# A change to a kernel

A Trainium2 kernel in raw Bass. Each change is traced through the code before it is run; then its result is given, and at the end why.

## The inputs

From the reference program:

~~~python
D_MODEL = 1024
BATCH = 1
SEQ = 256
DEPTH = 2
N_MIXERS = 2
HEAD_DIM = 64
N_HEADS = D_MODEL // HEAD_DIM
N_RWKV = (DEPTH + 1) // 2
N_MOBA = DEPTH // 2
DECAY_LORA = max(32, int(round(1.8 * D_MODEL ** 0.5 / 32)) * 32)
AAA_LORA = max(32, int(round(1.8 * D_MODEL ** 0.5 / 32)) * 32)
GATE_LORA = max(32, int(round(0.6 * D_MODEL ** 0.8 / 32)) * 32)
GN_EPS = HEAD_DIM * 1e-5
MOBA_BLOCK = 256
MOBA_TOPK = 3
Q_CHUNK = 128
ROPE_THETA = 10000.0
D_FF = -(-8 * D_MODEL // (3 * 256)) * 256
ALPHA = (2 * DEPTH) ** 0.25
BETA = (8 * DEPTH) ** -0.25
LN_EPS = 1e-5
DEPTH_2 = 1
N_MEM = 256
D_MIX = D_MODEL
ML_HEADS = 4
ML_DH = D_MIX // 2 // ML_HEADS
ML_W = ML_HEADS * ML_DH
ML_CHUNK = 64
CONV_W = 4
FX_HEADS = 8
FX_DH = (D_MIX - ML_W) // FX_HEADS
FX_W = FX_HEADS * FX_DH
Q_BLOCK = 128
X_HEADS = 4
X_DH = D_MODEL // X_HEADS
D_FF_2 = 4 * D_MODEL
EPS = 1e-6
IN_SIZES = (2 * ML_W, ML_W, ML_W, ML_HEADS, ML_HEADS, FX_W, FX_W, FX_W, FX_HEADS)
def setup_inputs(seed=0):
    out = dict(first_inputs(seed))
    for name, value in second_inputs(seed + 1).items():
        if name != "x":
            out[name + "_2"] = value
    return out
def setup_inputs(seed=0):
    import zlib
    import numpy as np
    out = dict(_drawn_inputs(seed))
    spreads = {}
    factors = {'rwkv_w1': 7.351,
     'rwkv_w2': 7.217,
     'rwkv_a0': 5.047,
     'rwkv_k_k': 7.266,
     'rwkv_k_a': 4.284,
     'rwkv_gn_g': 4.895,
     'rwkv_gn_b': 7.794,
     'ml_conv_b_2': 8.0,
     'ml_b_i_2': 64.0,
     'ml_b_f_2': 31.176,
     'fx_b_f_2': 26.648,
     'ln_x_2': 5.053,
     'ln_mem_2': 3.577}
    for name, (base, spread) in spreads.items():
        noise = np.random.default_rng([zlib.crc32(name.encode()), seed]).standard_normal(out[name].shape)
        drawn = base * np.exp(spread * noise) if base else spread * noise
        out[name] = __import__('jax').numpy.asarray(drawn.astype(out[name].dtype))
    for name, factor in factors.items():
        out[name] = (out[name] * factor).astype(out[name].dtype)
    return out
~~~

## The kernel

This version passes the check below. Parts that the changes do not touch are left out, as marked.

~~~python
from contextlib import ExitStack
import numpy as np
import concourse.bass as bass
from concourse import mybir
F32 = mybir.dt.float32
F32R = mybir.dt.float32r
ALU = mybir.AluOpType
ACT = mybir.ActivationFunctionType
AX_X = mybir.AxisListType.X
P = 128
T = 256
TT = T // P
# ... lines 13 to 29 left out
HB = 64
NL = 6
def constants():
# ... lines 33 to 35 left out
    c["ident"] = i == j
# ... lines 37 to 39 left out
    ih, jh = i % HB, np.arange(HB)[None, :]
    for n in range(NL):
        s = 1 << n
        c[f"level{n}"] = (ih // (2 * s) == jh // (2 * s)) & (ih // s < jh // s)
# ... lines 44 to 104 left out
CONST_SETS = {
    "base": ["ident", "causal"],
    "rwkv": ["headones", "strict", "incl"] + [f"level{n}" for n in range(NL)] + ["ident_h", "reset", "headsel"],
# ... lines 108 to 110 left out
    at, out = 0, {}
# ... lines 112 to 123 left out
def build(nc, d, out, upto=99):
    plan, first = weight_plan()
    n_slabs = len(plan)
    with ExitStack() as ctx:
# ... lines 128 to 131 left out
        ps = ctx.enter_context(nc.psum_tensor("ps", [P, 8, 512], F32))
# ... lines 133 to 151 left out
        ident = base_c[:, 0:P]
        causal = base_c[:, P:4 * P]
        with ExitStack() as a_rw:
# ... lines 155 to 176 left out
            with ExitStack() as a:
                dd_m = [sb(f"dd_{n}", [P, TT, 2, 4, HB], where=a) for n in ("a", "b")]
                nt_m, w_m = (sb(n, [P, TT, 4, HB], where=a) for n in ("nt_m", "w_m"))
                off_m = [sb(f"off_{n}", [HB, TT, 4, HB], where=a) for n in ("a", "b")]
# ... lines 181 to 352 left out
        def level_banks(t, at):
            return ps[:, 2 + 2 * t:4 + 2 * t, 2 * HB * at:2 * HB * at + 2 * HB].rearrange("p b (h c) -> p b h c", h=2)
        def by_bank(ap):
            return ap.rearrange("p (b h) c -> p b h c", b=2)
# ... lines 357 to 490 left out
        def _(act):
# ... lines 492 to 655 left out
            def chain_step(g, k):
                z = chain_bank(g, k)
                low, high = slice(0, HB), slice(HB, P)
# ... lines 659 to 679 left out
            def take_near(g):
                n = side_at(g, S_NT)
                act.wait_ge(side_ready, n + 1)
                nc.scalar.copy(nt_m[:, :, :, :].rearrange("p t h c -> p (t h c)"), ps[:, side_bank(n), :]).then_inc(side_act, 1)
            def take_turned(g, slot, t):
                act.wait_ge(inv_taken[t], SLOTS * g + slot + 1)
                nc.scalar.copy(by_bank(dd_m[g % 2][:, t, 1]), level_banks(t, 1)).then_inc(turned_taken[t], 1)
# ... lines 687 to 1182 left out
        def _(dve):
# ... lines 1184 to 1259 left out
                    dve.wait_ge(mix_lo_done, 4)
                V.tensor_tensor_scan(flat(cum), rc("reset"), flat(sw[:, k4, :]), 0.0, ALU.mult, ALU.add).then_inc(cum_ready, 1)
            def modified_k(g):
                dve.wait_ge(k_scale_ready, g + 1)
                V.tensor_tensor(kmod[:, :, :], kmod[:, :, :], k_fm[:, 4 * g:4 * g + 4, :], ALU.mult).then_inc(kmod_ready, 1)
            def normalized_k(g, m):
                at = slice(4 * g + 2 * m, 4 * g + 2 * m + 2)
                dve.wait_ge(norm_taken, g + 1)
                link(V.tensor_scalar(norm_k[:, at, :], norm_k[:, at, :], 1e-12, None, ALU.max))
                link(V.reciprocal(norm_k[:, at, :], norm_k[:, at, :]))
                V.scalar_tensor_tensor(kk[:, at, :], k_fm[:, at, :], pcol("rwkv_k_k", 2 * g + m), norm_k[:, at, :],
                                       ALU.mult, ALU.mult).then_inc(kk_ready, 1)
            def a_tilde(g):
                k4 = slice(4 * g, 4 * g + 4)
                dve.wait_ge(exp_done, g + 1)
                dve.wait_ge(kk_ready, 2 * g + 2)
                dve.wait_ge(kmod_ready, g + 1)
                V.scalar_tensor_tensor(k_fm[:, k4, 0], kk[:, k4, 0], -1.0, first_decay[:, :], ALU.mult, ALU.mult)
                V.scalar_tensor_tensor(k_fm[:, k4, 1:P], kk[:, k4, 1:P], -1.0, e_pos[:, :, 0:P - 1],
                                       ALU.mult, ALU.mult).then_inc(a_ready, 1)
            def y_mean(g):
                dve.wait_ge(chain_taken, chain_at(g, C_Y1) + 1)
                link(V.tensor_reduce(ymean[:, :], y_sb[:, :, :], AX_X, ALU.add))
                V.tensor_scalar(ymean[:, :], ymean[:, :], 1.0 / HD, None, ALU.mult).then_inc(ymean_ready, 1)
            def y_variance(g):
                dve.wait_ge(ysq_ready, g + 1)
                V.tensor_reduce(yvar[:, :], y_sq[:, :, :], AX_X, ALU.add).then_inc(yvar_ready, 1)
            def mix_out_low(g, k=S_YT):
                wait_side(dve, side_at(g, k))
                f = slice(0, T) if g < 3 else tok(int(k == S_YU))
                V.tensor_tensor(mix_lo[:, 2 * g:2 * g + 2, f], (y_fm if g < 3 else y_last_fm)[:, :, f], mix_hi[:, 2 * g:2 * g + 2, f].bitcast(F32),
                                ALU.subtract).then_inc(rwkv_lo_done, 1)
            def last_statistics(t):
                at = slice(4 * t, 4 * t + 4)
                y, mean, y2 = y_last[:, at, :], last_mean[:, at], y_last_sq[:, at, :]
                dve.wait_ge(chain_taken, chain_at(3, (C_Y0, C_Y1)[t]) + 1)
                link(V.tensor_reduce(mean, y, AX_X, ALU.add))
                link(V.scalar_tensor_tensor(y, along(mean, HD), -1.0 / HD, y, ALU.mult, ALU.add))
                link(V.tensor_tensor(y2, y, y, ALU.mult))
                V.tensor_reduce(last_var[:, at], y2, AX_X, ALU.add).then_inc(yvar_ready, 1)
            def last_outputs(t):
                at = slice(4 * t, 4 * t + 4)
                y = y_last[:, at, :]
                dve.wait_ge(ysd_ready, 1 + t)
                link(V.reciprocal(last_rs[:, at], last_sd[:, at]))
                link(V.tensor_tensor(y, y, along(last_rs[:, at], HD), ALU.mult))
                dve.wait_ge(bonus_ready, 1)
                flat2 = y.rearrange("p h c -> p (h c)")
                link(V.tensor_tensor(flat2, flat2, e_neg[:, 2 * t:2 * t + 2, :].rearrange("p a c -> p (a c)"), ALU.mult))
                V.tensor_tensor(flat2, flat2, e_pos[:, 2 * t:2 * t + 2, :].rearrange("p a c -> p (a c)"), ALU.add)\
                 .then_inc(y_ready, 1)
            def take_scores(g):
                dd = dd_m[g % 2]
                n = side_at(g, S_AB)
                dve.wait_ge(side_ready, n + 1)
                V.tensor_tensor(dd[:, :, 0, :, :], ps[:, side_bank(n), :].rearrange("p (t h c) -> p t h c", t=TT, h=4),
                                rc("level0").unsqueeze(1).unsqueeze(1).broadcast_to([P, TT, 4, HB]), ALU.mult).then_inc(side_dve, 1)
                wait_side(dve, n)
                for t in range(TT):
                    four = dd[:, t, 0, :, :]
                    V.tensor_tensor(four, four, over(rc("ident_h"), 4), ALU.add).then_inc(near_taken[t], 1)
            def take_pair(g, k):
                t, n = int(k in (S_BA1, S_KA1)), side_at(g, k)
                for q in range(2):
                    dve.wait_ge(side_ready, n + q + 1)
                    z = ps[:, side_bank(n + q), :].rearrange("p (h s c) -> p h s c", h=2, s=2)
                    at = slice(2 * q, 2 * q + 2)
                    if k in (S_BA0, S_BA1):
                        V.tensor_copy(off_m[g % 2][:, t, at, :], z[0:HB, :, 0, HB:P])
                        ins = V.tensor_tensor(rb[:, g % 2, t, at, :], z[:, :, 1, :], over(rc("incl"), 2), ALU.mult)
                    else:
                        flat2 = z.rearrange("p h s c -> p h (s c)")
                        ins = V.tensor_tensor(akrk_m[g % 2][:, t, at, :, :].rearrange("p h s c -> p h (s c)"), flat2,
                                              over(rc("strict", 0, 2 * P), 2), ALU.mult)
                    ins.then_inc(side_dve, 1)
            def take_half_level(g, slot):
                n, dd = slot // 2 + 1, dd_m[g % 2]
                for t in range(TT):
                    dve.wait_ge(inv_ready[t], SLOTS * g + slot + 1)
                    if slot % 2 == 0:
                        mask = rc(f"level{n}").unsqueeze(1).unsqueeze(1).broadcast_to([P, 2, 2, HB])
                        V.tensor_tensor(by_bank(w_m[:, t]), level_banks(t, 0), mask, ALU.mult).then_inc(inv_taken[t], 1)
                    else:
                        d = by_bank(dd[:, t, 0])
                        V.tensor_tensor(d, level_banks(t, 0), d, ALU.add).then_inc(inv_taken[t], 1)
            def gate_low(g):
                dve.wait_ge(gate_hi_done, g + 1)
                V.tensor_tensor(g2_lo[:, :], g2, g2_hi[:, :].bitcast(F32), ALU.subtract)
                low = g2b_s[2 * LORA_B:GB, :]
                V.tensor_tensor(low, g2b[2 * LORA_B:GB], low.bitcast(F32), ALU.subtract).then_inc(gate_lo_done, 1)
            def lo_quarter(i, q):
                at = slice(512 * q, 512 * q + 512)
                dve.wait_ge(hi_done, i + 1)
                ins = V.tensor_tensor(slab_lo(i)[:, at], w_raw[:, i % RAW, at], slab_hi(i)[:, at].bitcast(F32), ALU.subtract)
                if q == 3:
                    ins.then_inc(lo_done, 1)
            decays(0)
            for m in range(2):
                normalized_k(0, m)
            modified_k(0)
            lo(8)
            a_tilde(0)
            lo(9)
            for m in range(2):
                normalized_k(1, m)
            lo(10)
            take_scores(0)
            for m in range(2):
                normalized_k(2, m)
            for g in range(4):
                for slot in range(SLOTS):
                    if slot == SLOTS - 1 and g < 3:
                        take_scores(g + 1)
                    take_half_level(g, slot)
                    if g and slot == 4:
                        gate_low(g - 1)
                    if (g, slot - slot % 4) in LO_QUARTERS:
                        lo_quarter(LO_QUARTERS[g, slot - slot % 4], slot % 4)
                    if g == 0 and slot in (7, 8):
                        normalized_k(3, slot - 7)
                    elif (g, slot) == (1, 6):
                        dve.wait_ge(kk_ready, 8)
                    for n, k in side_steps(g, slot):
                        if k in PAIRS:
                            take_pair(n, k)
                    if g and slot == 5:
                        y_mean(g - 1)
                    elif slot == 5:
                        dve.wait_ge(sig_hi_done, 1)
                        V.tensor_tensor(sig_lo[:, :], sig_g, sig_hi[:, :].bitcast(F32), ALU.subtract)
                        V.tensor_tensor(sig_b[LORA_B:2 * LORA_B, :], sig_g2, sig_b[0:LORA_B, :].bitcast(F32), ALU.subtract)\
                         .then_inc(sig_lo_done, 1)
                    if slot == 4 and g > 1:
                        mix_out_low(g - 2)
                    if g < 3:
                        if slot == 0:
                            decays(g + 1)
                        elif slot == 1:
                            modified_k(g + 1)
                        elif slot == 4:
                            a_tilde(g + 1)
                    if g and slot == 8:
                        y_variance(g - 1)
            gate_low(3)
            lo(first["rwkv_o"] + WS)
            last_statistics(0)
            last_outputs(0)
            mix_out_low(2)
            last_statistics(1)
            mix_out_low(3)
            last_outputs(1)
            lo(first["rwkv_o"] + 1 + WS)
            mix_out_low(3, S_YU)
            def after(i, r=0, per=0):
                lo(refill(i), r, per)
            def add_product(src, scale, t, n, last_slab, product, base=0):
                if t and n:
                    dve.wait_ge(slab_done, last_slab + 1)
                else:
                    dve.wait_ge(bank_done, 3 * (product - 1) + 2 * t + n + 1)
                at = src[:, t, 512 * n:512 * n + 512]
                if product == 7:
                    return V.scalar_tensor_tensor(at, ps[:, base + 2 * t + n, :], rstd[:, t:t + 1], at, ALU.mult, ALU.add)
                return V.scalar_tensor_tensor(at, at, scale, ps[:, base + 2 * t + n, :], ALU.mult, ALU.add)
            def half_statistics(t, n):
                return V.bn_stats(stats[:, t, n, :], x_tm[:, t, 512 * n:512 * n + 512])
            def mean_variance(t):
# ... lines 1427 to 1659 left out
            V.tensor_tensor(sel[:, :], ident[:, 0:12], ident[:, 32:RS], ALU.add).then_inc(sel_set, 1)
# ... lines 1661 to 1737 left out
            def rows(u, n):
# ... lines 1739 to 1749 left out
            for j in range(4):
                rows(j, j)
# ... lines 1752 to 1776 left out
            rows(0, 4)
            after(memory_slab(1))
            rows(1, 5)
            rows(2, 6)
# ... lines 1781 to 1785 left out
            rows(3, 7)
# ... lines 1787 to 1801 left out
            rows(0, 8)
            after(memory_slab(4))
            rows(1, 9)
            out_low(O_FX, se_o, slice(4, 6))
            for b in range(2):
# ... lines 1807 to 1811 left out
                if b == 0:
                    rows(2, 10)
                out_low(O_FX + 1 + b, se_o, slice(2 * b, 2 * b + 2))
            rows(3, 11)
# ... lines 1816 to 1858 left out
        def _(pe):
# ... lines 1860 to 1913 left out
            mm = nc.tensor.matmul
            fence = chain(pe, pe_step)
            def warm(z, n):
                for _ in range(n):
                    mm(z[:, 0:P], ident, ident, start=True, stop=True)
            pe.wait_ge(blank_set, 1)
            pe.wait_ge(xt_loaded[0], 16)
            for _ in range(12):
                mm(ps[:, 7, 0:P], av[:, 0, :], av[:, 0, :], start=True, stop=True)
# ... lines 1923 to 1930 left out
            for k in range(KT):
                for n, w in enumerate((w1, a1)):
                    last = mm(ps[LORA * n:LORA * n + LORA, 4, 0:T], w[:, k, :], mixed[:, n, k, :], start=k == 0, stop=k == KT - 1)
# ... lines 1934 to 1945 left out
            def halves_of(h):
                return slice(HB * h, HB * h + HB)
            def side_step(g, k):
# ... lines 1949 to 1951 left out
                if k == S_BON:
                    pe.wait_ge(prep_ready, g + 1)
                    for t in range(TT):
                        for m in range(2):
                            last = mm(z[:, 4 * t + 2 * m:4 * t + 2 * m + 2], kk[:, 4 * g + 2 * m + t, :], rk_sel[:, 2 * g + m, :],
                                      start=True, stop=True)
                elif k == S_BK:
                    pe.wait_ge(prep_ready, g + 1)
                    for s, src in ((0, b_t), (1, k_t)):
                        for m in range(2):
                            last = nc.tensor.transpose(z[:, P * (2 * s + m):P * (2 * s + m) + P], src[:, 2 * m, :], ident)
                elif k == S_G:
                    pe.wait_ge(sig_lo_done, 1)
                    pe.wait_ge(gate_lo_done, g + 1)
                    for t in range(TT):
                        three(z[:, T * t:T * t + T], sig_hi[:, tok(t)], sig_lo[:, tok(t)], g2_hi[:, :], g2_lo[:, :], True, False)
                        last = mm(z[:, T * t:T * t + T], sig_b[:, tok(t)], g2b_s[:, :], start=False, stop=True)
                elif k in PAIRS:
                    t, src = int(k in (S_BA1, S_KA1)), b_t if k in (S_BA0, S_BA1) else k_t
                    both = (z, free_side(n + 1))
                    c0 = HB if k in (S_BA0, S_BA1) else 0
                    for m in range(2):
                        for q in range(2):
                            f = slice(HD * q, HD * q + HD)
                            last = mm(both[q][:, T * m + c0:T * m + T], src[f, 2 * m + t, :],
# ... lines 1977 to 1979 left out
                else:
                    pe.wait_ge(y_ready, g + 1 + (k == S_YU))
                    y2 = (y_sb if g < 3 else y_last)[:, :, :].rearrange("p (t h) c -> p t (h c)", t=TT)
                    for m in range(2):
                        for t in range(TT) if g < 3 else (int(k == S_YU),):
                            last = nc.tensor.transpose(z[:, T * m + P * t:T * m + P * t + P], y2[:, t, P * m:P * m + P], ident)
                last.then_inc(side_ready, 1)
            def decay_and_rate(g):
                both = [ps[:, n, :] for n in RATE_BANKS[g]]
                for m in range(2):
                    for q, z in enumerate(both):
                        f = slice(LORA * q, LORA * q + LORA)
                        last = mm(z[:, T * m:T * m + T], wa2[f, 256 * g + P * m:256 * g + P * m + P], lora_wa[f, :],
# ... lines 1993 to 1995 left out
            def key_norm(g):
                pe.wait_ge(kk2_ready, g + 1)
                mm(ps[:, NORM_BANK[g], :], rc("headones"), k_squared[:, 4 * g:4 * g + 4, :].rearrange("p a b -> p (a b)"),
                   start=True, stop=True).then_inc(norm_ready, 1)
            def near_scores(g):
# ... lines 2001 to 2005 left out
                for phase in range(2):
                    for t in range(TT):
                        for m in range(2):
                            for hf in range(2):
                                for z, q in ((ab, phase), (nt, 1 - phase)):
                                    f, s = slice(HD * q, HD * q + HD), 2 * q + m
                                    at = slice(256 * t + HB * s, 256 * t + HB * s + HB)
                                    b_h, a_h = b_t[f, 2 * m + t, halves_of(hf)], ar[f, 2 * g + m, t, 0, halves_of(hf)]
                                    if z is ab:
                                        ab_last = mm(z[halves_of(hf), at], b_h, a_h, start=True, stop=True)
                                    else:
                                        nt_last = mm(z[halves_of(hf), at], a_h, b_h, start=True, stop=True)
# ... lines 2018 to 2021 left out
            def from_state(g, part, z, last_of_half):
                for m in range(2):
# ... lines 2024 to 2027 left out
                    for f in (halves_of(0), halves_of(1)):
                        last = mm(z[f, P * m:P * m + P], ar[:, 2 * g + m, 1, part, f],
# ... lines 2030 to 2032 left out
            def chain_step(g, k):
                z = chain_bank(g, k)
                dd, rb_g, akrk_g, off_g = dd_m[g % 2], rb[:, g % 2], akrk_m[g % 2], off_m[g % 2]
                v = lambda t, h: v_tm[:, t, 256 * g + HD * h:256 * g + HD * h + HD]
                t = int(k in (C_U1, C_SA1, C_V1, C_SB1))
                both = (halves_of(0), halves_of(1))
                if k in (C_U0, C_U1):
                    for s, h in enumerate(HEADS):
                        for f in both:
                            last = mm(z[f, HD * h:HD * h + HD], akrk_g[:, t, s, 0, f], v(t, h), start=s == 0,
# ... lines 2043 to 2045 left out
                elif k in (C_SA0, C_SA1, C_SB0, C_SB1):
                    half = halves_of(int(k in (C_SB0, C_SB1)))
                    pe.wait_ge(chain_taken, chain_at(g, k))
                    pe.wait_ge(inv_taken[t], SLOTS * (g + 1))
                    for s, h in enumerate(HEADS):
                        last = mm(z[half, HD * h:HD * h + HD], dd[half, t, 0, s, :], u_m[half, HD * h:HD * h + HD],
                                  start=True, stop=True)
                elif k in (C_V0, C_V1):
                    pe.wait_ge(chain_taken, chain_at(g, k))
                    for s, h in enumerate(HEADS):
                        last = mm(z[HB:P, HD * h:HD * h + HD], off_g[:, t, s, :], sa_m[0:HB, t, HD * h:HD * h + HD],
                                  start=False, stop=s == 3)
                elif k == C_ST:
                    pe.wait_ge(chain_taken, chain_at(g, k))
                    for h in range(4):
                        q, m = head(h)
                        o = z[q, HD * m:HD * m + HD]
                        mm(o, bk_tm[:, 0, m, q], sa_m[:, 0, HD * h:HD * h + HD], start=True, stop=False)
                        last = mm(o, bk_tm[:, 1, m, q], v(0, h), start=False, stop=True)
                else:
                    t = int(k == C_Y1)
                    for s, h in enumerate(HEADS):
                        for f in both:
                            last = mm(z[f, HD * h:HD * h + HD], akrk_g[:, t, s, 1, f], v(t, h), start=s == 0, stop=False)
                    if t:
                        last = from_state(g, 1, z, False)
                    pe.wait_ge(chain_taken, chain_at(g, (C_SB0, C_SB1)[t]) + 1)
                    for s, h in enumerate(HEADS):
                        for f in both:
                            at = slice(HD * h, HD * h + HD)
                            last = mm(z[f, at], rb_g[:, t, s, f], sa_m[:, t, at], start=False, stop=s == 3)
                last.then_inc(chain_ready, 1)
            pe.wait_ge(mix_lo_done, 3)
            for i in range(4, 8):
                pe.wait_ge(proj_taken, i - 3)
                if i == 6:
                    pe.wait_ge(rate_taken, 8)
                wide_fm(i, rx_hi, rx_lo, i % 4)
                if i == 4:
                    pe.wait_ge(lora1_out, 1)
                    pe.wait_ge(lora2_loaded, 32)
                    pe.wait_ge(consts_loaded, 32)
                    decay_and_rate(0)
                    pe.wait_ge(proj_taken, 4)
                    decay_and_rate(1)
                    pe.wait_ge(proj_taken, 5)
                    decay_and_rate(2)
                    pe.wait_ge(mixed_ready, 7)
                    pe.wait_ge(gate1_loaded, 16)
                    for lo_c, hi_c, at in ((0, P, 0), (P, GLORA, T)):
                        for k in range(KT):
                            last = mm(ps[0:hi_c - lo_c, 5, at:at + T], g1[:, k, lo_c:hi_c], mixed[:, 1, k, :],
                                      start=k == 0, stop=k == KT - 1)
                    last.then_inc(lora1_mm, 1)
                    pe.wait_ge(rate_taken, 2)
                    key_norm(0)
                    pe.wait_ge(rate_taken, 4)
                    decay_and_rate(3)
                elif i == 7:
                    key_norm(1)
                    key_norm(2)
            pe.wait_ge(mix_lo_done, 4)
            pe.wait_ge(proj_taken, 7)
            wide_tm(8, mix_hi, mix_lo, v_bank(8))
            pe.wait_ge(lora1_out, 2)
            key_norm(3)
            pe.wait_ge(norm_taken, 2)
            near_scores(0)
            pe.wait_ge(proj_taken, 8)
            wide_tm(9, mix_hi, mix_lo, v_bank(9))
            pe.wait_ge(norm_taken, 4)
            pe.wait_ge(proj_taken, 10)
            def v_part(n):
                i, t, k = 10 + n // (TT * KT), n // KT % TT, n % KT
                if t == 0 and k == 0:
                    wait_slab(pe, i)
                wh, wl = wview(slab_hi(i), "wide"), wview(slab_lo(i), "wide")
                last = three(ps[:, v_bank(i), T * t:T * t + T], mix_hi[:, k, tok(t)], mix_lo[:, k, tok(t)], wh[:, k, :], wl[:, k, :],
                             k == 0, k == KT - 1)
                if t and k == KT - 1:
                    last.then_inc(slab_done, 1)
            def value_parts(slot, t):
                n0 = 2 * sum(V_PARTS[:slot]) + t * V_PARTS[slot]
                for part in range(n0, n0 + V_PARTS[slot]):
                    v_part(part)
            for g in range(4):
                for slot in range(SLOTS):
                    n, dd = slot // 2 + 1, dd_m[g % 2]
                    links = chain_steps(g, slot)
                    for t in range(TT):
                        if slot == 0:
                            pe.wait_ge(near_taken[t], g + 1)
                            wait_side(pe, side_at(g, S_NT))
                            if g:
                                pe.wait_ge(inv_taken[t], SLOTS * g)
                        else:
# ... lines 2142 to 2158 stand in the diff
                    if (g, slot) == (1, 0):
                        pe.wait_ge(proj_taken, 12)
                    for step in links[0:1]:
                        chain_step(*step)
                    for m, k in side_steps(g, slot):
                        side_step(m, k)
                    for step in links[1:2]:
                        chain_step(*step)
                    if g == 0:
                        value_parts(slot, 1)
                    if slot == NEAR_SLOT and g < 3:
                        near_scores(g + 1)
            def out_unit(i, t, n):
                wait_slab(pe, first["rwkv_o"] + i)
                wh, wl = (wview(z(first["rwkv_o"] + i), "tall") for z in (slab_hi, slab_lo))
                f, c = tok(t), slice(512 * n, 512 * n + 512)
                for k in range(2):
                    last = three(ps[:, 2 + 2 * t + n, :], mix_hi[:, 2 * i + k, f], mix_lo[:, 2 * i + k, f], wh[:, k, c], wl[:, k, c],
                                 i == 0 and k == 0, i == 3 and k == 1)
                if t and n:
                    last.then_inc(slab_done, 1)
                elif i == 3:
                    last.then_inc(bank_done, 1)
            units = [(i, t, n) for i in range(3) for t in range(TT) for n in range(2)]
            side_step(3, S_BK)
            chain_step(3, C_U0)
            for t in range(TT):
                pe.wait_ge(inv_taken[t], SLOTS * 4)
            pe.wait_ge(rwkv_lo_done, 2)
            for k, unit in zip((C_SA0, C_V0, C_SB0, C_ST, C_Y0, C_U1, C_SA1), units):
                out_unit(*unit)
                chain_step(3, k)
            side_step(3, S_G)
            out_unit(*units[7])
            chain_step(3, C_V1)
            side_step(2, S_YT)
            chain_step(3, C_SB1)
            warm(free_side(side_at(3, S_YT)), 7)
            pe.wait_ge(rwkv_lo_done, 3)
            out_unit(*units[8])
            chain_step(3, C_Y1)
            side_step(3, S_YT)
            for unit in units[9:]:
                out_unit(*unit)
            for t in range(TT):
                if t:
                    side_step(3, S_YU)
                    warm(ps[:, side_bank(side_at(3, S_YT)), :], 4)
                pe.wait_ge(rwkv_lo_done, 4 + t)
                for n in range(2):
                    out_unit(3, t, n)
            def transposed(q, t, ks):
                n, src = FM_NORMS.index(q), x_tm if q in (6, 7) else xn
                for k in ks:
                    if t == 0 and k == 0:
                        pe.wait_ge(xn0_ready, n + 1)
                    if t and k == 0 and q in BY_PARTS:
                        pe.wait_ge(xn_first, BY_PARTS.index(q) + 1)
                    if t and k == (2 if q in BY_PARTS else 0):
                        pe.wait_ge(xn_dve, n + 1)
                    if t and k == 4:
                        pe.wait_ge(xn_rest, n + 1)
                    at = T * (k % 2) + P * t
                    last = nc.tensor.transpose(ps[:, feature_bank(q, k), at:at + P], src[:, t, P * k:P * k + P], ident)
                    if t:
                        last.then_inc(tr_ready, 1)
            def transposes(q, waits=((0, 0), (0, 0), (0, 0))):
                for t in range(TT):
                    warm(ps[:, waits[t][0], :], waits[t][1])
                    transposed(q, t, range(KT))
                warm(ps[:, waits[2][0], :], waits[2][1])
            def last_two(a, b, hi_a, lo_a, hi_b, lo_b, b_ready, q=None):
                wait_slab(pe, a)
                for n in range(2):
                    tall_unit(a, hi_a, lo_a, False, False, 0, n)
                pe.wait_ge(*b_ready)
                wait_slab(pe, b)
                for n in range(2):
                    tall_unit(b, hi_b, lo_b, False, True, 0, n)
                for n in range(2):
# ... lines 2239 to 2279 left out
            def p_transposes(u, s, kind):
                pe.wait_ge(p_ready, u + 1)
                for n, (c0, tq, tk) in enumerate(BLOCKS[kind]):
                    at = (0 if tk == 0 else (P if kind == "causal" else T)) + P * tq if kind == "full" else P * n
                    last = nc.tensor.transpose(ps[:, 4 + u % 4, at:at + P], s[:, u % 4, c0:c0 + P], ident)
# ... lines 2285 to 2293 left out
            def moba_scores(g):
# ... lines 2295 to 2297 left out
                for t, c0, c1 in CAUSAL:
                    for m in range(2):
                        for h in range(4):
                            f = slice(HD // 2 * h, HD // 2 * h + HD // 2)
                            last = mm(ps[:, 4 + h, c0:c1], ma_q2[f, m, tok(t)], ma_k2[f, m, 0:c1 - c0], start=m == 0, stop=m == 1)
# ... lines 2303 to 2307 left out
            def moba_outputs(g):
# ... lines 2309 to 2311 left out
                for m in range(2):
                    pe.wait_ge(pt_taken, 4 * g + 2 * m + 2)
                    for t in range(TT):
                        for h in (2 * m, 2 * m + 1):
                            last = mm(ps[head(h)[0], bank, T * m + P * t:T * m + T], ma_vv[:, g % 2, t, HD * h:HD * h + HD],
# ... lines 2317 to 2370 left out
            def gate_columns():
                pe.wait_ge(gate_rows, 1)
                for t in range(TT):
                    last = nc.tensor.transpose(ps[:, 3, HD * t:HD * t + HD], gst[:, tok(t)], ident[0:HD, 0:HD])
# ... lines 2375 to 2382 left out
            def row(n):
# ... lines 2384 to 2389 left out
                mm(ps[:, 3, 0:T], gsel[:, n, :], gi_s if n < 4 else gst_s, start=True, stop=True).then_inc(row_ready, 1)
            for name, n, kind in (("ml_qk", 4, wide_fm), ("ml_v", 2, wide_tm), ("ml_o", 2, wide_tm),
                                  ("fx_qk", 4, wide_fm), ("fx_v", 2, wide_tm)):
                for j in range(n):
# ... lines 2394 to 2396 left out
                    if name == "ml_qk" and j == 2:
                        pe.wait_ge(factor_spread, 1)
                        for t in range(TT):
                            last = nc.tensor.transpose(ps[:, 5, P * t:P * t + P], factor_wide[:, t, :], ident)
# ... lines 2401 to 2406 left out
            def fx_scores(g):
# ... lines 2408 to 2410 left out
                for m in range(2):
                    for t, c0, c1 in CAUSAL:
                        for h in (2 * m, 2 * m + 1):
                            q = head(h)[0]
                            last = mm(ps[:, 4 + h, c0:c1], fx_q[q, 2 * g + m, tok(t)], fx_k[q, 2 * g + m, 0:c1 - c0],
# ... lines 2416 to 2421 left out
            def fx_outputs(g):
                for m in range(2):
                    pe.wait_ge(pt_taken, U_FX + 4 * g + 2 * m + 2)
                    for t in range(TT):
                        for h in (2 * m, 2 * m + 1):
                            at = slice(256 * g + HD * h, 256 * g + HD * h + HD)
                            last = mm(ps[head(h)[0], 4, T * m + P * t:T * m + T], fx_v[:, t, at], se_p[:, h, T * t:T + P * t],
                                      start=t == 0, stop=t == 1)
                last.then_inc(o_ready, 1)
            def ml_transposes():
                pe.wait_ge(ml_ready, 1)
                for b in range(2):
                    for m in range(2):
                        for t in range(TT):
                            last = nc.tensor.transpose(ps[:, b, T * m + P * t:T * m + P * t + P],
                                                       ml_y[:, 4 * t + 2 * b + m, :], ident)
# ... lines 2438 to 2440 left out
            for u in range(4):
                for t, c0, c1 in CAUSAL:
                    last = mm(ps[:, 4 + u, c0:c1], conv_out[:, u, tok(t)], conv_out[:, 4 + u, 0:c1 - c0], start=True, stop=True)
# ... lines 2444 to 2452 left out
            for t in range(TT):
                for u in range(4):
# ... lines 2455 to 2457 left out
                    last = mm(o, se_p[:, u, P * t:P * t + P], v(0), start=True, stop=not t)
                    if t:
                        last = mm(o, se_p[:, u, T:T + P], v(1), start=False, stop=True)
# ... lines 2461 to 2501 left out
            def cross_scores(u):
                pe.wait_ge(p_taken, P_FIRST["x_q"] + u + 1)
                for t in range(TT):
                    for k in range(2):
                        last = mm(ps[:, 4 + u, T * t:T * t + T], xq_fm[:, 2 * u + k, tok(t)], xk_fm[:, 2 * u + k, 0:T],
                                  start=k == 0, stop=k == 1)
                last.then_inc(scores_ready, 1)
            def cross_outputs(u):
                pe.wait_ge(pt_taken, U_X + u + 1)
                for m in range(2):
                    for tk in range(TT):
                        last = mm(ps[:, 4 + u, T * m:T * m + T], gain[:, tk, T * u + P * m:T * u + P * m + P],
# ... lines 2514 to 2594 left out
~~~

## The check

Each version is built for the chip and then run in the instruction-level simulator with its race detector on. The run must end, and the outputs must be finite and agree with the reference within bounds. A version can fail by a data race, a semaphore race, a deadlock, NaN or inf, wrong values, a read of memory that it has not written, or a refusal by the build. The simulator fills memory that was never written with NaN and refuses most reads of bytes that still belong to an earlier tile.

## Change 1, to the kernel above

~~~diff
--- before.py
+++ after.py
@@ -2142,17 +2142,22 @@
                             pe.wait_ge(inv_taken[t], SLOTS * g + slot)
                         if slot % 2:
                             pe.wait_ge(turned_taken[t], (NL - 1) * g + n)
-                        blocks = [(h, f, halves_of(f), halves_of(f if h < 2 else 1 - f)) for j in range(2) for h in (j, j + 2)
-                                  for f in range(2)]
-                        level = lambda h, rows, at: ps[rows, 2 + 2 * t + h // 2, 2 * HB * at + HB * (h % 2):2 * HB * at + HB * (h % 2) + HB]
+                        blocks = [(2 * j + (f ^ x), f, halves_of(f), halves_of(f ^ x)) for j in range(2) for x in range(2) for f in range(2)]
+                        level = lambda rows, b, at: ps[rows, 2 + 2 * t + b // 2, 2 * HB * at + HB * (b % 2):2 * HB * at + HB * (b % 2) + HB]
+                        crossed = lambda h, f: 2 * f + h // 2
                         if slot % 2 == 0:
                             for h, f, here, there in blocks:
-                                mm(level(h, there, 0), nt_m[here, t, h], dd[here, t, 0, h], start=True, stop=True)
-                            for h, f, here, there in blocks:
-                                last = mm(level(h, there, 1), dd[here, t, 0, h], ident[here, here], start=True, stop=True)
+                                mm(level(there, crossed(h, f), 0), nt_m[here, t, h], dd[here, t, 0, h], start=True, stop=True)
+                            for j in range(2):
+                                for f in range(2):
+                                    here = halves_of(f)
+                                    last = nc.tensor.transpose(level(slice(0, P), 2 * f + j, 1),
+                                                               dd[here, t, 0, 2 * j:2 * j + 2, :].rearrange("p h c -> p (h c)"),
+                                                               ident[here, here])
                         else:
                             for h, f, here, there in blocks:
-                                last = mm(level(h, here, 0), dd[there, t, 1, h], w_m[there, t, h], start=True, stop=True)
+                                last = mm(level(here, h, 0), dd[there, t, 1, crossed(h, f)], w_m[there, t, crossed(h, f)],
+                                          start=True, stop=True)
                         last.then_inc(inv_ready[t], 1)
                         if g == 0 and t == 0:
                             value_parts(slot, 0)
~~~

### Trace

1. The diff is one hunk, in the PE loop over `g`, `slot`, `t`.
 - `blocks`: the tuple becomes `(2j + (f^x), f, halves_of(f), halves_of(f^x))`, so the order and the `here`/`there` pairing change.
 - `level`: it now takes `(rows, b, at)`. It still covers PSUM banks 2+2t and 3+2t, columns 0..127 (`at`=0) and 128..255 (`at`=1).
 - `crossed(h, f) = 2*f + h//2` is new.
 - Even slots: the product goes to `level(there, crossed, 0)`. Eight identity matmuls become four `nc.tensor.transpose` calls of [64,128] into [128,64].
 - Odd slots: operands are indexed by `crossed`, and the output is `level(here, h, 0)`.
 - Semaphores are untouched: `inv_ready`, `inv_taken`, `turned_taken`.

2. Do the blocks still cover all (h, f)? In issue order with j=0: x=0 gives (0,0), (1,1); x=1 gives (1,0), (0,1). With j=1: (2,0), (3,1), (3,0), (2,1). That is all eight, each once. In each, `there` is half h%2, since h%2 = f^x.

3. Even-slot product layout. `nt_m[here, t, h]` and `dd[here, t, 0, h]` both sit in half f, so K=64 on one row half. The output is rows h%2, index 2f+h//2. The table is (0,0)→rows 0, index 0; (1,0)→rows 1, index 0; (2,0)→rows 0, index 1; (3,0)→rows 1, index 1; (0,1)→rows 0, index 2; (1,1)→rows 1, index 2; (2,1)→rows 0, index 3; (3,1)→rows 1, index 3. These are eight distinct places, and every element that DVE reads through `level_banks(t, 0)` is written.

4. Even-slot transposes. For (j,f) = (0,0) the input is `dd[0:64, t, 0, 0:2, :]`, contiguous, flattened to [64,128]. The identity is `ident[0:64, 0:64]`. The output is [128,64] in bank 2+2t, columns 128..191. Rows 0..63 hold head slot 0 turned, rows 64..127 head slot 1 turned, so block (h,f) lands at rows h%2, index 2f+h//2, exactly the place of its product. For (1,1): input partitions 64..127, slots 2 and 3, identity `ident[64:128, 64:128]` on the same partitions, bank 3+2t, columns 192..255. Four outputs of 64 columns fill both banks' 128..255 range. Contraction partitions agree and M=128, N=64 fit the array. The declaration line of `sb` is left out, so dd's default dtype is not printed; the neighbouring code already transposes such tiles into the F32 `ps`.

5. Do the readers agree? `take_half_level` on an even slot copies `level_banks(t, 0)` times the mask into `by_bank(w_m[:, t])`: index b*2+c holds bank b, column block c. Index 2f+j is therefore bank f, block j, as written. The mask `level{n}` uses `ih = i % HB`, so it is the same for both row halves, and moving a block between halves keeps it right. `take_turned` copies `level_banks(t, 1)` into `dd[:, t, 1]` by the same rule.

6. Odd-slot values. For (1,0): operands `dd[64:128, t, 1, 0]` and `w_m[64:128, t, 0]`, which step 3 and step 4 place for (1,0). The output is rows 0..63, bank 2+2t, column block 1. DVE adds `level_banks(t, 0)` to `by_bank(dd[:, t, 0])`, so it reaches `dd[0:64, t, 0, 1]`. For (3,1): operands rows 64..127 index 3, output rows 64..127, bank 3+2t, block 1, head slot 3. The arithmetic is unchanged from the former version.

7. Semaphores and reuse. Slot 0 waits `near_taken[t]`, and the others wait `inv_taken[t] >= SLOTS*g + slot`. The odd slot waits `turned_taken[t] >= 5g + n`, so ACT has read the `at`=1 columns before the next even slot rewrites them. `last` is now the final transpose; the tensor engine page says matmuls complete in program order, so the increment on it covers the products. ACT still reads after `inv_taken`, so ACT and DVE do not meet in a bank.

8. Accumulation bits. All products are `start=True, stop=True` with no later partial sum in these columns, so a clear of the bank's bits by a transpose harms nothing between the two loops.

9. PE against PE. The Trainium skill's PSUM page says two TensorE writes from different row tiles of one tiling mode into one bank and quadrant at the same time collide, with an error from 4 fp32 columns per matmul up; program order does not prevent it. How did the former blocks behave? For h<2 row half f wrote rows f of bank 2+2t; for h>=2 row half f wrote rows 1-f of bank 3+2t. On odd slots bank 2+2t rows 0..63 came only from row half 0, and bank 3+2t rows 0..63 only from row half 1. No bank and quadrant had two row tiles.

10. New even slots: row half f writes only bank 2+2t+f, in both the products and the transposes, since index 2f+j has bank f. Clean.

11. New odd slots, t=0, j=0, in order:
 - (0,0): contraction rows 0..63, output rows 0..63, bank 2, columns 0..63.
 - (1,1): rows 64..127, output rows 64..127, bank 2, columns 64..127.
 - (1,0): contraction rows 64..127, output rows 0..63, bank 2, columns 64..127.
 - (0,1): contraction rows 0..63, output rows 64..127, bank 2, columns 0..63.
 
 The first and third write bank 2, quadrants 0 and 1, from different row tiles. The second and fourth do so in quadrants 2 and 3. All four occupy distinct 64x64 parts of the array, so they may overlap; the tensor engine page gives about 4 ns between starts on distinct row groups. No `wait_ge` or `fence` stands between them. j=1 repeats it in bank 3, t=1 in banks 4 and 5, on every odd slot of every g.

12. Does something else separate them? Only the second block stands between the first and third, and it is on another row and column half, so it does not hold the third back until the first has drained. Elsewhere the printed code gives each row half its own bank: `both[q]` in PAIRS and `decay_and_rate`, and `4 + h` in `fx_scores`. The odd branch is the place that breaks this separation.

13. Weighing. Layout, masks, transposes and semaphore counts close, so wrong values, hang and unwritten reads are unlikely. The open fault is in `mm(level(here, h, 0), dd[there, t, 1, crossed(h, f)], ...)`: two row tiles write one bank and quadrant with nothing ordering them, first at g=0, slot 1, t=0. The forecast is a PSUM bank conflict, with the remaining doubt being whether the detector counts two PE writes of different row tiles.

Verdict before the run: it fails with a data race (chance of passing: 36 in 100).

### Result

The version failed with a data race.

~~~text
PsumBankConflict: PSUM bank conflict (core 0): PE WRITE(ps) and the earlier PE WRITE(ps) both use PSUM bank 2, partitions 0-31, and nothing orders them: the earlier instruction is PE instruction #613 and engine PE is only synchronized with PE instructions through #588. PSUM collision: two Tensor Engine matmuls from different row tiles (stationary operands at SBUF partitions 0 and 64, tiling mode 64x64) write the same PSUM bank quadrant (partitions 0-63 and 0-63) without ordering. The PE array runs different row tiles of one tiling mode concurrently; on trn2 this is NRT error 1004 (PSUM_COLLISION) at 4 or more fp32 columns per matmul and silently wrong sums at 1-2 columns.
Prior Instruction I-4788 :  PE Matmult wait:S[turned_taken0]>=1 out=[dt.float32@ps_set+1024:[[4096, 64], [1, 64]]] in=[dt.float32@w_m_set:[[512, 64], [1, 64]], dt.float32@dd_a_set+256:[[1024, 64], [1, 64]]] start_tensor_calc=True stop_tensor_calc=True tile_size=(64, 64) tile_position=(0, 0) 
Current Instruction I-4790 :  PE Matmult out=[dt.float32@ps_set+1088:[[4096, 64], [1, 64]]] in=[dt.float32@w_m_set+32768:[[512, 64], [1, 64]], dt.float32@dd_a_set+65792:[[1024, 64], [1, 64]]] start_tensor_calc=True stop_tensor_calc=True tile_size=(64, 64) tile_position=(64, 0) 
~~~

## Trying a fix

Step 11 found this: in bank 2, partitions 0-31, I-4788 is block (0,0) from row tile 0 and I-4790 is block (1,0) from row tile 64. The repair picks the output bank by h % 2, the contraction half, and DVE must then read it so.

~~~diff
--- before.py
+++ after.py
@@ -1341,5 +1341,5 @@
                         V.tensor_tensor(by_bank(w_m[:, t]), level_banks(t, 0), mask, ALU.mult).then_inc(inv_taken[t], 1)
                     else:
-                        d = by_bank(dd[:, t, 0])
+                        d = dd[:, t, 0].rearrange("p (h b) c -> p b h c", b=2)
                         V.tensor_tensor(d, level_banks(t, 0), d, ALU.add).then_inc(inv_taken[t], 1)
             def gate_low(g):
@@ -2157,5 +2157,5 @@
                         else:
                             for h, f, here, there in blocks:
-                                last = mm(level(here, h, 0), dd[there, t, 1, crossed(h, f)], w_m[there, t, crossed(h, f)],
+                                last = mm(level(here, crossed(h, h % 2), 0), dd[there, t, 1, crossed(h, f)], w_m[there, t, crossed(h, f)],
                                           start=True, stop=True)
                         last.then_inc(inv_ready[t], 1)
~~~

Heads 0 and 2 now contract on rows 0-63 into bank 2+2t, heads 1 and 3 on rows 64-127 into bank 3+2t, matching the even slots' split. DVE's view maps bank b, block c to head 2c+b, so dd keeps its order. Counts are unchanged. The small risks are the strided in-place view and a second fault, such as the numerics or ordering of the transposes, which the first stop hid. Chance of passing: 88 in 100.

The patched version passed the check.

The run confirms the new banks and the strided in-place view in the simulator; the patched version was not run on a chip. The patch cures the fault: it adds no wait, because each row half now has its own bank in both kinds of slot. It keeps the four transposes and gives up no overlap that the change had. The two edits were tested only together.

## Why change 1 failed

The rule is in the Trainium skill's PSUM page and in the message: TensorE writes from different row tiles of one tiling mode must not meet in one bank and quadrant unordered. Disjoint columns do not help.

Before the change, `halves_of(f if h < 2 else 1 - f)` went with bank h//2, which left a single row half to each bank and quadrant.

A chip is harmed too: the same page reports a measured error 1004 at 4 or more fp32 columns per matmul, and these matmuls have 64.

The trace in hindsight. Step 11 and what step 12 says of the odd branch decided it, and both hold. Step 12 overstates one side point, that elsewhere the printed code gives each row half its own bank: `near_scores` sends `ab` row half `phase`, so both row halves write that bank in turn, and what orders the two phases is not shown in the printed lines. That does not touch the odd branch. The result settles the doubt left in step 13, whether the detector counts two PE writes from different row tiles. Step 4 left the dtype of `dd` open; the message prints `dt.float32`. Step 10 is borne out as well: the patched version leaves the even slots as they were and passed, so the products and transposes there needed no repair for the check.

To carry over. When a change re-pairs row-tiled matmul blocks or permutes their output slots, tabulate for every branch the row tile of the contraction, the PSUM bank and the output quadrants. Then check that matmuls from different row tiles of one tiling mode never write one bank and quadrant with only queue order between them.
